# PSUM bank reassignment in the pipelined RWKV chunk scan (triangular inverse levels, row Gram product, state update)

A Trainium2 kernel in raw Bass, reviewed for correctness before it was run.

## The reference

~~~python
import jax, jax.numpy as jnp
from jax import lax
import numpy as np
D_MODEL = 1024
BATCH = 1
SEQ = 1024
DEPTH = 1
DEC_BATCH = 8
DEC_SEQ = 8
PAST_LEN = 8192
PAGE_SIZE = 128
MIX_WIDTH = D_MODEL
C_CONV = MIX_WIDTH // 2
C_RWKV = MIX_WIDTH - C_CONV
HEAD_DIM = 64
N_HEADS = C_RWKV // HEAD_DIM
CONV_WIDTH = 31
D_DECAY_LORA = 64
D_AAA_LORA = 64
D_GATE_LORA = 128
D_SHIFT = 3 * C_RWKV + D_DECAY_LORA + D_AAA_LORA + D_GATE_LORA
D_IN = 2 * C_CONV + D_SHIFT
N_EXPERT_GROUPS = 4
EXPERTS_PER_GROUP = 8
TOP_K = 2
D_EXPERT = 256
RMS_EPS = 1e-6
LN_EPS = 1e-5
GN_EPS = 64e-5
RWKV_SPLITS = (C_RWKV, 2 * C_RWKV, 3 * C_RWKV, 3 * C_RWKV + D_DECAY_LORA,
               3 * C_RWKV + D_DECAY_LORA + D_AAA_LORA)
kernel_name = "hymba_conformer_rwkv7_hiermoe_step"
def rmsnorm(x, g):
    xf = x.astype(jnp.float32)
    y = xf * lax.rsqrt(jnp.mean(xf * xf, axis=-1, keepdims=True) + RMS_EPS)
    return (y * g.astype(jnp.float32)).astype(x.dtype)
def conv_mixer(u, conv_buf, conv_w, conv_b, ln_g, ln_b):
    val, gate = jnp.split(u, 2, axis=-1)
    h = val * jax.nn.sigmoid(gate)
    hx = jnp.concatenate([conv_buf.astype(h.dtype), h], axis=1)
    out = lax.conv_general_dilated(
        hx, conv_w.astype(hx.dtype)[:, None, :], window_strides=(1,), padding='VALID',
        dimension_numbers=('NWC', 'WIO', 'NWC'), feature_group_count=C_CONV) + conv_b
    new_buf = hx[:, -(CONV_WIDTH - 1):]
    of = out.astype(jnp.float32)
    mu = jnp.mean(of, axis=-1, keepdims=True)
    var = jnp.mean(jnp.square(of - mu), axis=-1, keepdims=True)
    of = (of - mu) * lax.rsqrt(var + LN_EPS) * ln_g.astype(jnp.float32) + ln_b.astype(jnp.float32)
    return jax.nn.silu(of).astype(u.dtype), new_buf
def wkv_step(S, inp):
    r_t, w_t, k_t, v_t, kk_t, a_t = inp
    sa = jnp.einsum('bhvk,bhk->bhv', S, -kk_t)
    S = (S * w_t[:, :, None, :] + sa[..., None] * (kk_t * a_t)[:, :, None, :]
         + v_t[..., None] * k_t[:, :, None, :])
    y = jnp.einsum('bhvk,bhk->bhv', S, r_t)
    return S, y
def rwkv_mixer(z, shift_buf, wkv_state, mu_shift, w0, w_decay_up, a0, w_aaa_up, w_gate_up,
               k_k, k_a, r_k, gn_g, gn_b):
    B, T, _ = z.shape
    f32 = jnp.float32
    z_prev = jnp.concatenate([shift_buf[:, None, :].astype(z.dtype), z[:, :-1]], axis=1)
    zs = z + (z_prev - z) * mu_shift
    new_shift = z[:, -1]
    r, k, v, wl, al, gl = jnp.split(zs, RWKV_SPLITS, axis=-1)
    w_log = -jax.nn.softplus(-(w0 + jnp.tanh(wl) @ w_decay_up).astype(f32)) - 0.5
    decay = jnp.exp(-jnp.exp(w_log))
    a = jax.nn.sigmoid((a0 + al @ w_aaa_up).astype(f32))
    g = jax.nn.sigmoid(gl) @ w_gate_up
    def heads(t):
        return t.astype(f32).reshape(B, T, N_HEADS, HEAD_DIM)
    kk = heads(k * k_k)
    kk = kk / jnp.maximum(jnp.sqrt(jnp.sum(kk * kk, axis=-1, keepdims=True)), 1e-12)
    k_mod = k.astype(f32) * (1.0 + (a - 1.0) * k_a.astype(f32))
    r_h, k_h, v_h, w_h, a_h = heads(r), heads(k_mod), heads(v), heads(decay), heads(a)
    xs = tuple(jnp.moveaxis(t, 1, 0) for t in (r_h, w_h, k_h, v_h, kk, a_h))
    S_final, y = lax.scan(wkv_step, wkv_state.astype(f32), xs)
    y = jnp.moveaxis(y, 0, 1)
    mu = jnp.mean(y, axis=-1, keepdims=True)
    var = jnp.mean(jnp.square(y - mu), axis=-1, keepdims=True)
    y_n = ((y - mu) * lax.rsqrt(var + GN_EPS)).reshape(B, T, C_RWKV)
    y_n = y_n * gn_g.astype(f32) + gn_b.astype(f32)
    bonus = jnp.sum(r_h * k_h * r_k.astype(f32).reshape(N_HEADS, HEAD_DIM), axis=-1,
                    keepdims=True) * v_h
    out = (y_n + bonus.reshape(B, T, C_RWKV)) * g.astype(f32)
    return out.astype(z.dtype), new_shift, S_final.astype(wkv_state.dtype)
def hier_moe(x, w_rg, b_rg, w_re, b_re, w_eg, w_eu, w_ed):
    B, T, D = x.shape
    xt = x.reshape(-1, D)
    g_logits = (xt @ w_rg + b_rg).astype(jnp.float32)
    g_prob = jax.nn.softmax(g_logits, axis=-1)
    g_idx = jnp.argmax(g_logits, axis=-1)
    e_logits = (xt @ w_re + b_re).astype(jnp.float32).reshape(-1, N_EXPERT_GROUPS, EXPERTS_PER_GROUP)
    e_in = jnp.take_along_axis(e_logits, g_idx[:, None, None], axis=1)[:, 0]
    top_vals, top_idx = lax.top_k(e_in, TOP_K)
    p_group = jnp.take_along_axis(g_prob, g_idx[:, None], axis=1)
    top_w = jax.nn.softmax(top_vals, axis=-1) * p_group
    comb_e = jnp.sum(jax.nn.one_hot(top_idx, EXPERTS_PER_GROUP, dtype=jnp.float32)
                     * top_w[..., None], axis=1)
    combine = comb_e[:, None, :] * jax.nn.one_hot(g_idx, N_EXPERT_GROUPS, dtype=jnp.float32)[:, :, None]
    y = jnp.zeros_like(xt)
    for gi in range(N_EXPERT_GROUPS):
        hg = jnp.einsum('nd,edf->nef', xt, w_eg[gi])
        hu = jnp.einsum('nd,edf->nef', xt, w_eu[gi])
        h = jax.nn.silu(hg) * hu * combine[:, gi, :, None].astype(xt.dtype)
        y = y + jnp.einsum('nef,efd->nd', h, w_ed[gi])
    return y.reshape(B, T, D)
def layer(x, conv_buf, shift_buf, wkv_state, lp):
    (norm1_g, w_in, conv_w, conv_b, conv_ln_g, conv_ln_b, mu_shift, w0, w_decay_up, a0,
     w_aaa_up, w_gate_up, k_k, k_a, r_k, gn_g, gn_b, w_out, norm2_g, w_router_group,
     b_router_group, w_router_expert, b_router_expert, w_exp_gate, w_exp_up, w_exp_down) = lp
    xn = rmsnorm(x, norm1_g)
    proj = xn @ w_in
    conv_out, new_conv = conv_mixer(proj[..., :2 * C_CONV], conv_buf, conv_w, conv_b,
                                    conv_ln_g, conv_ln_b)
    rwkv_out, new_shift, new_wkv = rwkv_mixer(proj[..., 2 * C_CONV:], shift_buf, wkv_state,
                                              mu_shift, w0, w_decay_up, a0, w_aaa_up,
                                              w_gate_up, k_k, k_a, r_k, gn_g, gn_b)
    h = x + jnp.concatenate([conv_out, rwkv_out], axis=-1) @ w_out
    h = h + hier_moe(rmsnorm(h, norm2_g), w_router_group, b_router_group, w_router_expert,
                     b_router_expert, w_exp_gate, w_exp_up, w_exp_down)
    return h, new_conv, new_shift, new_wkv
def setup_inputs(seed: int = 0) -> dict:
    key = jax.random.key(seed)
    ks = iter(jax.random.split(key, 40))
    f32 = jnp.float32
    def nrm(shape, scale):
        return jax.random.normal(next(ks), shape, f32) * scale
    L, G, E = DEPTH, N_EXPERT_GROUPS, EXPERTS_PER_GROUP
    return {
        "x_prompt": nrm((BATCH, SEQ, D_MODEL), 1.0),
        "x_sample": nrm((DEC_BATCH, DEC_SEQ, D_MODEL), 1.0),
        "state_conv": nrm((L, DEC_BATCH, CONV_WIDTH - 1, C_CONV), 0.5),
        "state_shift": nrm((L, DEC_BATCH, D_SHIFT), 1.0),
        "state_wkv": nrm((L, DEC_BATCH, N_HEADS, HEAD_DIM, HEAD_DIM), 0.1),
        "norm1_g": 1.0 + nrm((L, D_MODEL), 0.02),
        "w_in": nrm((L, D_MODEL, D_IN), D_MODEL ** -0.5),
        "conv_w": nrm((L, CONV_WIDTH, C_CONV), CONV_WIDTH ** -0.5),
        "conv_b": nrm((L, C_CONV), 0.02),
        "conv_ln_g": 1.0 + nrm((L, C_CONV), 0.02),
        "conv_ln_b": nrm((L, C_CONV), 0.02),
        "mu_shift": jax.random.uniform(next(ks), (L, D_SHIFT), f32),
        "w0": jax.random.uniform(next(ks), (L, C_RWKV), f32, -5.0, 1.0),
        "w_decay_up": nrm((L, D_DECAY_LORA, C_RWKV), 0.5 * D_DECAY_LORA ** -0.5),
        "a0": nrm((L, C_RWKV), 0.1),
        "w_aaa_up": nrm((L, D_AAA_LORA, C_RWKV), 0.5 * D_AAA_LORA ** -0.5),
        "w_gate_up": nrm((L, D_GATE_LORA, C_RWKV), D_GATE_LORA ** -0.5),
        "k_k": 0.85 + nrm((L, C_RWKV), 0.02),
        "k_a": 1.0 + nrm((L, C_RWKV), 0.02),
        "r_k": nrm((L, C_RWKV), 0.1),
        "gn_g": 1.0 + nrm((L, C_RWKV), 0.02),
        "gn_b": nrm((L, C_RWKV), 0.02),
        "w_out": nrm((L, MIX_WIDTH, D_MODEL), MIX_WIDTH ** -0.5),
        "norm2_g": 1.0 + nrm((L, D_MODEL), 0.02),
        "w_router_group": nrm((L, D_MODEL, G), D_MODEL ** -0.5),
        "b_router_group": nrm((L, G), 0.01),
        "w_router_expert": nrm((L, D_MODEL, G * E), D_MODEL ** -0.5),
        "b_router_expert": nrm((L, G * E), 0.01),
        "w_exp_gate": nrm((L, G, E, D_MODEL, D_EXPERT), D_MODEL ** -0.5),
        "w_exp_up": nrm((L, G, E, D_MODEL, D_EXPERT), D_MODEL ** -0.5),
        "w_exp_down": nrm((L, G, E, D_EXPERT, D_MODEL), D_EXPERT ** -0.5),
        "norm_f_g": 1.0 + nrm((D_MODEL,), 0.02),
    }
def reference(x_prompt, x_sample, state_conv, state_shift, state_wkv, norm1_g, w_in, conv_w,
              conv_b, conv_ln_g, conv_ln_b, mu_shift, w0, w_decay_up, a0, w_aaa_up, w_gate_up,
              k_k, k_a, r_k, gn_g, gn_b, w_out, norm2_g, w_router_group, b_router_group,
              w_router_expert, b_router_expert, w_exp_gate, w_exp_up, w_exp_down, norm_f_g):
    B = x_prompt.shape[0]
    dt = x_prompt.dtype
    h_p, h_s = x_prompt, x_sample
    conv_p, shift_p, wkv_p, conv_s, shift_s, wkv_s = [], [], [], [], [], []
    for l in range(DEPTH):
        lp = (norm1_g[l], w_in[l], conv_w[l], conv_b[l], conv_ln_g[l], conv_ln_b[l], mu_shift[l],
              w0[l], w_decay_up[l], a0[l], w_aaa_up[l], w_gate_up[l], k_k[l], k_a[l], r_k[l],
              gn_g[l], gn_b[l], w_out[l], norm2_g[l], w_router_group[l], b_router_group[l],
              w_router_expert[l], b_router_expert[l], w_exp_gate[l], w_exp_up[l], w_exp_down[l])
        h_p, c, s, w = layer(h_p,
                             jnp.zeros((B, CONV_WIDTH - 1, C_CONV), dt),
                             jnp.zeros((B, D_SHIFT), dt),
                             jnp.zeros((B, N_HEADS, HEAD_DIM, HEAD_DIM), dt), lp)
        conv_p.append(c); shift_p.append(s); wkv_p.append(w)
        h_s, c, s, w = layer(h_s, state_conv[l], state_shift[l], state_wkv[l], lp)
        conv_s.append(c); shift_s.append(s); wkv_s.append(w)
    y_prompt = rmsnorm(h_p, norm_f_g)
    y_sample = rmsnorm(h_s, norm_f_g)
    return (y_prompt, y_sample, jnp.stack(conv_p), jnp.stack(shift_p), jnp.stack(wkv_p),
            jnp.stack(conv_s), jnp.stack(shift_s), jnp.stack(wkv_s))
_drawn_inputs = setup_inputs
def setup_inputs(seed=0):
    import zlib
    import numpy as np
    out = dict(_drawn_inputs(seed))
    spreads = {}
    factors = {'conv_ln_b': 9.32,
     'k_k': 14.599,
     'gn_g': 4.613,
     'gn_b': 12.202,
     'b_router_group': 9.47,
     'b_router_expert': 15.106,
     'norm_f_g': 8.397,
     'conv_b': 4.013,
     'conv_ln_g': 5.733,
     'norm2_g': 3.707}
    for name, (base, spread) in spreads.items():
        noise = np.random.default_rng([zlib.crc32(name.encode()), seed]).standard_normal(out[name].shape)
        drawn = base * np.exp(spread * noise) if base else spread * noise
        out[name] = __import__('jax').numpy.asarray(drawn.astype(out[name].dtype))
    for name, factor in factors.items():
        out[name] = (out[name] * factor).astype(out[name].dtype)
    return out
~~~

## The kernel before

This version failed with a data race:

~~~text
PsumBankConflict: PSUM bank conflict (core 0): DVE READ(ps) and the earlier PE WRITE(ps) both use PSUM bank 4, partitions 0-31, and nothing orders them: the earlier instruction is PE instruction #806 and engine DVE is only synchronized with PE instructions through #799. Two engines may not access one 2048-byte PSUM bank within the same 32-partition quadrant at the same time, reads included and whether or not their bytes overlap (here partitions 0-63 on PE and 0-127 on DVE): the bank is one single-ported RAM per partition and the hardware does not arbitrate. On trn2 the NEFF runs to completion and NRT reports TRAINIUM_NC_ERROR_TYPE_PSUM_COLLISION (NRT_EXEC_COMPLETED_WITH_ERR, code 1004), a colliding read can return corrupted data and a colliding Activation or DVE write is mostly dropped; measured for every pairing of a PE write, an Activation read or write and a DVE read or write in one block, clean across quadrants and across banks. Order the two with a semaphore wait, or put them on different banks. (neuron-cc's scheduler fences such pairs, in a pass concourse does not run; Tile serializes the accesses to each PSUM bank.)
Prior Instruction I-3898 :  PE Matmult out=[dt.float32@ps_set+2496:[[4096, 64], [1, 64]]] in=[dt.float32@arena_set+34680:[[46864, 64], [1, 64]], dt.float32@arena_set+45432:[[46864, 64], [1, 64]]] start_tensor_calc=True stop_tensor_calc=True tile_size=(64, 64) tile_position=(0, 0) 
[cut]
~~~

Parts that the change does not touch are left out, as marked.

~~~python
from contextlib import ExitStack
import numpy as np
import concourse.bass as bass
from concourse import mybir
F32 = mybir.dt.float32
U32 = mybir.dt.uint32
ALU = mybir.AluOpType
ACT = mybir.ActivationFunctionType
AX = mybir.AxisListType
P = 128
D = 1024
DC = D // P
SEQ = 1024
SB, ST = 8, 8
NS = SB * ST
N = SEQ + NS
NT = SEQ // P + 1
C = 512
CT = C // P
HD = 64
W = 31
HB = W - 1
DS = 1792
ZT = DS // P
MT = (2 * C + DS) // P
NG, EG = 4, 8
NE = NG * EG
F = 256
TOPK = 2
UT = 4
HS = P // 2
RW = 4
NUNIT = NE + (N * TOPK - NE) // HS
NUP = -(-NUNIT // UT) * UT
RMS_EPS, LN_EPS, GN_EPS = 1e-6, 1e-5, 64e-5
LOGW = -float(np.exp(-0.5))
BIG = 1.0e30
HXW = HB + SEQ + SB * (HB + ST)
ZW = 1 + SEQ + SB * (1 + ST)
LV = 6
LV8 = 3
PR = {}
# ... lines 43 to 45 left out
NPR = sum(c for _, c in PR.values())
VAL, GATE, RR, KK, VV, WA, GL = 0, 4, 8, 12, 16, 20, 21
ORDER = [t for c in range(CT) for t in (GATE + c, VAL + c)] + [WA, GL] + [KK + c for c in range(CT)] \
    + [RR + c for c in range(CT)] + [VV + c for c in range(CT)]
NCONV = 2 * CT
def rows_of(i):
    return P if i < NT - 1 else NS
def hybrid_decoder_step(nc, x_prompt, x_sample, state_conv, state_shift, state_wkv, norm1_g, w_in, conv_w, conv_b,
# ... lines 54 to 58 left out
    with ctx:
        def sb(name, shape, dt=F32):
            return ctx.enter_context(nc.sbuf_tensor(name, shape, dt))
        def sem(name):
            return ctx.enter_context(nc.semaphore(name))
        xn2_rows = nc.dram_tensor("xn2_rows", (N, D), F32, kind="Internal").ap()
        y_rows = nc.dram_tensor("y_rows", (N * TOPK, D), F32, kind="Internal").ap()
# ... lines 66 to 91 left out
        ARENA = 46864
# ... lines 93 to 102 left out
        O_ZS = 0
        O_XN = O_ZS + ZT * N
        O_R1 = O_XN + DC * N
        O_HX = O_R1
        O_WIN = O_HX + CT * HXW
        O_XR = O_WIN + 6 * DC * P
        O_CO = O_XR + 5 * D
        O_EX = O_CO + CT * N
# ... lines 111 to 118 left out
        O_LD = O_CO
# ... lines 120 to 126 left out
        ps = ctx.enter_context(nc.psum_tensor("ps", [P, 8, 512], F32))
# ... lines 128 to 131 left out
        TG = [(0, 3), (3, 6), (6, SB)]
        SK = HB + ST
# ... lines 134 to 147 left out
        TL = CT * P
        AR = [take(CT, 2, P) for _ in range(3)]
        vtok = [take(2, CT, 64) for _ in range(2)]
        btok = [take(2, CT, 64) for _ in range(2)]
        assert off[0] == O_HX + 10 * C
        off[0] += NS
# ... lines 154 to 158 left out
        MM = take(2, CT, 64)
# ... lines 160 to 162 left out
        XX = take(2, 2, CT, 64)
        XF = take(2, CT, 64)
        assert off[0] <= O_XR
        off[0] = O_EX
        PT = take(2, CT, 64)
        SS = [take(CT, 64) for _ in range(2)]
        RHS, UU = take(CT, 64), take(CT, 64)
        ktok = [gain[:, c * C:(c + 1) * C].rearrange("p (c h n) -> p c h n", c=2, h=CT) for c in range(2)]
        GK = [late[:, 0:2 * C].rearrange("p (c h e n) -> p c h e n", c=2, h=CT, e=2),
              at(O_ZS + WA0 * N, 2, CT, 2, 64)]
# ... lines 173 to 177 left out
        assert off[0] <= O_R1
        V8.append(XX[:, 1, :, :, :].rearrange("p e h n -> p (e h n)").rearrange("p (b n) -> p b n", b=SB))
        U8 = [t.rearrange("p h n -> p (h n)").rearrange("p (b n) -> p b n", b=SB) for t in (e_ex, e_neg)]
        s_stage = AR[0][:, 0:2, :, :].rearrange("p h e n -> p (h e n)")
        S_IN, S_NEW, S_OUT = (7, 3, 5, 7), (5, 6, 7, 5), (0, 2, 0, 2)
# ... lines 183 to 199 left out
        O_RT = O_ZS + NT * D + 2 * D
        NCOL = NUP // 2
# ... lines 202 to 216 left out
        O_OH = off[0]
# ... lines 218 to 245 left out
        WSZ = 3 * DC * F
# ... lines 247 to 252 left out
        O_W = off[0]
# ... lines 254 to 261 left out
        YS = 3
# ... lines 263 to 299 left out
        NL = 2 * (LV - 1)
        rhs_psum, rhs_done, u_psum, u_done = (sem(n) for n in ("rhs_psum", "rhs_done", "u_psum", "u_done"))
        s_psum, s_sum, s_done, y_psum, y_done = (sem(n) for n in ("s_psum", "s_sum", "s_done", "y_psum", "y_done"))
        def conv_tile(i, r):
            return co[:, :, i * P:i * P + r]
# ... lines 305 to 367 left out
        def _(sp):
            def load_x(i):
                if i >= 3:
                    sp.wait_ge(xn_done, i - 2)
                src = x_prompt[0, i * P:(i + 1) * P, :] if i < NT - 1 else x_sample.rearrange("b t d -> (b t) d")
                sp.dma_start(x_in[i % 3][0:rows_of(i), :], src).then_inc(x_loaded[i % 3], 16)
            load_x(0)
            sp.dma_start(gain[:, :], norm1_g[0, :].partition_broadcast(P)).then_inc(gain1_in, 16)
# ... lines 376 to 429 left out
            for i in range(NT):
                r = rows_of(i)
                if i >= 3:
                    sp.wait_ge(h_done, i - 2)
                src = x_prompt[0, i * P:(i + 1) * P, :] if i < NT - 1 else x_sample.rearrange("b t d -> (b t) d")
                sp.dma_start(xres[i % 3][0:r, :], src).then_inc(x_loaded[i % 3], 16)
                if i >= 2:
                    j = i - 2
# ... lines 438 to 444 left out
            def load_gate_up(e):
                for part, w in enumerate((w_exp_gate, w_exp_up)):
                    src = w[0].rearrange("g e (p c) n -> (g e) p (c n)", c=DC)
                    sp.dma_start(wring[:, e % RW, part * DC * F:(part + 1) * DC * F], src[e])\
                        .then_inc(wgu_in[e % RW], 16)
            def load_down(e):
                src = w_exp_down[0].rearrange("g e (c p) n -> (g e) p c n", c=2)
                sp.dma_start(wring[:, e % RW, 2 * DC * F:].rearrange("p (c n) -> p c n", c=2), src[e])\
                    .then_inc(wd_in[e % RW], 16)
            def expert_arrived(e):
# ... lines 455 to 502 left out
        N_TABLES = 18
        @block.gpsimd
        def _(pool):
# ... lines 506 to 581 left out
            pool.wait_ge(decay_done, NT)
            pool.memset(SS[0], 0.0).then_inc(s_done, 1)
            def first_xt(j):
                nc_, r = chunks_of(j), 0
                pool.wait_ge(pt_done, j + 1)
                pool.tensor_tensor(XX[:, 0:nc_, 1, :, :], PT[:, 0:nc_, :, :],
                                   mask_lv0t[:, :].unsqueeze(1).unsqueeze(1).broadcast_to([P, nc_, CT, 64]), ALU.mult)\
                    .then_inc(xt1_done, 1)
            def scaled_r_k(j):
# ... lines 591 to 625 left out
            def gather(u, s):
# ... lines 627 to 629 left out
                pool.indirect_dma_start(out=xg[s], out_offset=None, in_=xn2_rows,
                                        in_offset=bass.IndirectOffsetOnAxis(ap=g_idx[s][:, :], axis=0),
                                        bounds_check=N - 1, oob_is_err=False).then_inc(xg_in[s], 16)
            def scatter(u, turn, j):
                pool.wait_ge((ye_act, ye_dve)[j % 2], 2 * turn + j // 2 + 1)
# ... lines 635 to 637 left out
                pool.indirect_dma_start(out=y_halves, out_offset=bass.IndirectOffsetOnAxis(ap=s_idx[j][:, :], axis=0),
                                        in_=ye[j], in_offset=None, bounds_check=2 * N * TOPK - 1, oob_is_err=False)\
                    .then_inc(ye_out[j], 16)
            def pool_step(turn, j, left):
# ... lines 642 to 654 left out
        def _(act):
# ... lines 656 to 727 left out
                act.activation(ksq, nkk[:, hp, :], ACT.Square).then_inc(ksq_done, 1)
            act.wait_ge(knorm_part, CT)
            act.activation(knorm[0:8, :], banks(0, 3)[0:8, 0:N], ACT.Sqrt).then_inc(knorm_root, 1)
            for c in range(CT):
                act.wait_ge(cdev_done, c + 1)
                act.wait_ge(knorm_part, CT)
                if c:
                    act.wait_ge(cvar_part, c)
                act.activation(conv_sq, co[:, c, :], ACT.Square).then_inc(csq_done, 1)
            act.wait_ge(cvar_done, 1)
            for v in conv_rstd:
                ins = act.activation(v, v, ACT.Sqrt)
            ins.then_inc(cstd_done, 1)
            def exps(j):
                r = tokens_of(j)
                if r == P:
                    cum = ps[:, 0:2, :].rearrange("p b (h e n) -> p (b h) e n", h=2, e=2)
                else:
                    cum = banks(0).rearrange("p (h e n) -> p h e n", h=CT, e=2)
                act.wait_ge(c_psum, j + 1)
                if j:
                    act.wait_ge(prod_done, j)
                    act.wait_ge(prod2_done, j)
                act.activation(e_neg[:, :, 0:r], cum[:, :, 0, :], ACT.Exp, scale=-1.0)
                act.activation(e_ex[:, :, 0:r], cum[:, :, 1, :], ACT.Exp)
                act.activation(e_in[:, :, 0:r], cum[:, :, 0, :], ACT.Exp).then_inc(e_done, 1)
            def tok_copy(j, m, dst, b):
                act.wait_ge(tok_psum, 3 * j + m + 1)
                if j >= 2:
                    act.wait_ge(y_psum, 2 * (j - 1))
                nc_ = chunks_of(j)
                act.activation(dst[j % 2][:, 0:nc_, :, :], banks(b)[:, 0:nc_ * CT * 64].rearrange(
                    "p (c h n) -> p c h n", c=nc_, h=CT), ACT.Copy).then_inc(tok_done, 1)
            def x_copies(j, k):
                for c in range(chunks_of(j)):
                    act.wait_ge(xx_psum, level_count(j, k, c))
                    if k < levels_of(j):
                        src = banks(5 + c).rearrange("p (e h n) -> p e h n", e=2, h=CT)
                        act.activation(XX[:, c, :, :, :], src, ACT.Copy).then_inc(x_done, 1)
                    else:
                        src = banks(5 + c)[:, 256:512].rearrange("p (h n) -> p h n", h=CT)
                        act.activation(XF[:, c, :, :], src, ACT.Copy).then_inc(x_done, 1)
            def rhs_copy(n):
                act.wait_ge(rhs_psum, n + 1)
                act.activation(RHS, banks(7)[:, 0:CT * 64].rearrange("p (h n) -> p h n", h=CT), ACT.Copy)\
                    .then_inc(rhs_done, 1)
            def u_copy(n):
                act.wait_ge(u_psum, n + 1)
                act.activation(UU, banks(7)[:, 0:CT * 64].rearrange("p (h n) -> p h n", h=CT), ACT.Copy)\
                    .then_inc(u_done, 1)
            def y_copy(i, c, b):
                act.wait_ge(y_psum, 2 * i + c + 1)
                act.wait_ge(ln_done, i + 1)
                act.activation(yT[:, i, :, c * 64:c * 64 + 64], banks(b)[:, 0:CT * 64].rearrange(
                    "p (h n) -> p h n", h=CT), ACT.Copy).then_inc(y_done, 1)
            def conv_sigmoid(i):
                r = tokens_of(i)
                act.wait_ge(c_psum, i + 1)
                act.wait_ge(ln_step, 4 * i + 4)
                act.activation(conv_sig(i, r), conv_tile(i, r), ACT.Sigmoid).then_inc(ln_sig, 1)
            exps(0)
            for j in range(NT):
                i = j - 1
                if j:
                    rhs_copy(2 * i)
                tok_copy(j, 0, vtok, 0)
                tok_copy(j, 1, btok, 1)
                if j:
                    u_copy(2 * i)
                x_copies(j, 1)
                tok_copy(j, 2, ktok, 0)
                x_copies(j, 2)
                if j:
                    y_copy(i, 0, 2)
                    rhs_copy(2 * i + 1)
                if j < NT - 1:
                    x_copies(j, 3)
                    exps(j + 1)
# ... lines 806 to 907 left out
        def _(pe):
# ... lines 909 to 955 left out
            def tail(step, dst, srcs):
                if step:
                    pe.wait_ge(tail_copied, step)
                else:
                    pe.wait_ge(last_done, ZT)
                    pe.wait_ge(hx_ready, CT)
                for j, src in enumerate(srcs):
                    ins = pe.transpose(dst[0:src.shape[1], j * P:(j + 1) * P], src, ident[:, :])
                ins.then_inc(tail_psum, 1)
            for h in range(2):
# ... lines 966 to 1019 left out
            def cumulate(j):
# ... lines 1021 to 1026 left out
                        ins = pe.matmul(banks(hp // 2)[:, hp % 2 * 256:hp % 2 * 256 + 256],
                                        sgw[:, j, hp * P:(hp + 1) * P], tri_cum.rearrange(
                                            "p e c t -> p (e c t)"), start=True, stop=True)
                    else:
                        ins = pe.matmul(banks(0)[:, hp * P:hp * P + P], sgw[0:r, j, hp * P:(hp + 1) * P],
                                        tri_cum8[:, :, :].rearrange("p e t -> p (e t)"), start=True, stop=True)
                ins.then_inc(c_psum, 1)
            def heads(dst, lhs, rhs, first=True, last=True, alone=False):
                for hp in range(CT):
                    for p in (0, 64):
                        h = slice(p, p + 64)
                        ins = pe.matmul(dst[h, hp * 64:hp * 64 + 64], lhs[h, hp, :], rhs[h, hp, :],
                                        start=alone or (first and hp == 0), stop=alone or last, skip_group_check=True)
                return ins
            def to_tokens(j, b, src):
                for c in range(chunks_of(j)):
                    for hp in range(CT):
                        for p in (0, 64):
                            h = slice(p, p + 64)
                            ins = pe.matmul(banks(b)[h, (c * CT + hp) * 64:(c * CT + hp + 1) * 64],
                                            src[h, hp, c * 64:c * 64 + 64], ident[h, h], start=True, stop=True)
                ins.then_inc(tok_psum, 1)
            def gram(j, lhs, done):
                for c in range(chunks_of(j)):
                    t = slice(c * 64, c * 64 + 64)
                    for hp in range(CT):
                        for p in (0, 64):
                            h = slice(p, p + 64)
                            ins = pe.matmul(banks(2 + c)[h, hp * P:(hp + 1) * P], lhs[h, hp, t],
                                            AR[j % 3][h, hp, :, t], start=True, stop=True)
                ins.then_inc(done, 1)
            def gram_rows(j):
                for c in range(chunks_of(j)):
                    t = slice(c * 64, c * 64 + 64)
                    for hp in range(CT):
                        for p in (0, 64):
                            h = slice(p, p + 64)
                            ins = pe.matmul(banks(4)[h, (c * CT + hp) * 64:(c * CT + hp + 1) * 64],
                                            AR[j % 3][h, hp, 0, t], bt[h, hp, t], start=True, stop=True)
                ins.then_inc(gl_psum, 1)
            def level_y(j, k):
                for c in range(chunks_of(j)):
                    if k == 1:
                        pe.wait_ge(x1_done, j + 1)
                    else:
                        pe.wait_ge(x_done, level_count(j, k - 1, c))
                    heads(banks(4)[:, c * 256:c * 256 + 256], PT[:, c, :, :], XX[:, c, 0, :, :], alone=True)\
                        .then_inc(yl_psum, 1)
            def level_x(j, k):
                for c in range(chunks_of(j)):
                    if k == 1:
                        pe.wait_ge(xt1_done, j + 1)
                    pe.wait_ge(mm_done, level_count(j, k, c))
                    if k < levels_of(j):
                        heads(banks(5 + c)[:, 0:256], XX[:, c, 1, :, :], MM[:, c, :, :], alone=True)
                    heads(banks(5 + c)[:, 256:512], MM[:, c, :, :], XX[:, c, 1, :, :], alone=True)\
                        .then_inc(xx_psum, 1)
            def chain_rhs(i, c):
                n = 2 * i + c
                pe.wait_ge(s_done, n + 1)
                pe.wait_ge(u_done, n)
                if c == 0:
                    pe.wait_ge(gk_done, i + 1)
                    pe.wait_ge(tok_done, 3 * i + 3)
                heads(banks(7)[:, 0:256], GK[i % 2][:, c, :, 0, :], vtok[i % 2][:, c, :, :], last=False)
                heads(banks(7)[:, 0:256], AR[i % 3][:, :, 0, c * 64:c * 64 + 64], SS[n % 2], first=False)\
                    .then_inc(rhs_psum, 1)
            def chain_u(i, c):
                n = 2 * i + c
                pe.wait_ge(rhs_done, n + 1)
                if c == 0:
                    pe.wait_ge(x_done, level_count(i, levels_of(i), chunks_of(i) - 1))
                heads(banks(7)[:, 0:256], XF[:, c, :, :], RHS, alone=True).then_inc(u_psum, 1)
            def chain_s(i, c):
                n = 2 * i + c
                pe.wait_ge(u_done, n + 1)
                heads(banks(7)[:, 256:512], ktok[i % 2][:, c, :, :], vtok[i % 2][:, c, :, :], last=False)
                heads(banks(7)[:, 256:512], btok[i % 2][:, c, :, :], UU, first=False).then_inc(s_psum, 1)
            def chain_y(i, c):
                n = 2 * i + c
                t = slice(c * 64, c * 64 + 64)
                pe.wait_ge(gk_done, i + 2)
                dst = banks(2 + c)[:, 0:256]
                heads(dst, SS[n % 2], AR[i % 3][:, :, 1, t], last=False)
                heads(dst, vtok[i % 2][:, c, :, :], GK[i % 2][:, c, :, 1, :], first=False, last=False)
                heads(dst, UU, GB1[i % 2][:, c, :, :], first=False).then_inc(y_psum, 1)
            cumulate(0)
            for j in range(NT):
                i = j - 1
                r = tokens_of(j)
                pe.wait_ge(prod_done, j + 1)
                pe.wait_ge(prod2_done, j + 1)
                if j:
                    pe.wait_ge(gk_done, j)
                    pe.wait_ge(y_done, 2 * j - 2)
                gram(j, bt, gb_psum)
                gram_rows(j)
                if j:
                    chain_rhs(i, 0)
                to_tokens(j, 0, zs[:, V0:V0 + CT, j * P:j * P + r])
                to_tokens(j, 1, bt)
                level_y(j, 1)
                if j:
                    chain_u(i, 0)
                pe.wait_ge(gb_done, j + 1)
                gram(j, kt, gk_psum)
                level_x(j, 1)
                pe.wait_ge(tok_done, 3 * j + 1)
                to_tokens(j, 0, kt)
                if j:
                    chain_s(i, 0)
                level_y(j, 2)
                if j:
                    chain_y(i, 0)
                level_x(j, 2)
                if j < NT - 1:
                    level_y(j, 3)
                if j:
                    chain_rhs(i, 1)
                if j < NT - 1:
                    level_x(j, 3)
                    cumulate(j + 1)
                    level_y(j, 4)
                if j:
                    chain_u(i, 1)
                if j < NT - 1:
                    level_x(j, 4)
                if j:
                    chain_s(i, 1)
                if j < NT - 1:
                    level_y(j, 5)
                if j:
                    chain_y(i, 1)
                if j < NT - 1:
                    level_x(j, 5)
            i8, n8 = NT - 1, 2 * (NT - 1)
            pe.wait_ge(s_done, n8 + 1)
            pe.wait_ge(tok_done, 3 * NT)
            for hp in range(CT):
                ins = pe.transpose(banks(0)[0:64, hp * P:(hp + 1) * P], SS[0][:, hp, :], ident[:, :])
            ins.then_inc(fin_psum, 1)
            pe.wait_ge(s_loaded, 32 * CT)
# ... lines 1169 to 1179 left out
            q8 = i8 % 2
            heads(banks(2)[:, 0:256], GK[q8][:, 0, :, 0, :], vtok[q8][:, 0, :, :], last=False)
            for hp in range(CT):
                rhs = banks(2)[:, hp * 64:hp * 64 + 64]
                for b in range(SB):
                    for p in (0, 64):
                        ins = pe.matmul(rhs[p:p + 64, :], A8[hp][p:p + 64, b, :], S8[hp][p:p + 64, b, :], start=False,
                                        stop=(b == SB - 1), skip_group_check=True)
            ins.then_inc(rhs_psum, 1)
            for hp in range(CT):
                for p in (0, 64):
                    y = banks(4)[p:p + 64, hp * 64:hp * 64 + 64]
                    pe.matmul(y, vtok[q8][p:p + 64, 0, hp, :], GK[q8][p:p + 64, 0, hp, 1, :], start=(hp == 0),
                              stop=False, skip_group_check=True)
                    for b in range(SB):
                        pe.matmul(y[:, b * ST:(b + 1) * ST], S8[hp][p:p + 64, b, :],
                                  AR[i8 % 3][p:p + 64, hp, 1, b * ST:(b + 1) * ST], start=False, stop=False,
                                  skip_group_check=True)
            pe.wait_ge(rhs_done, n8 + 1)
            heads(banks(3)[:, 0:256], XF[:, 0, :, :], RHS, alone=True).then_inc(u_psum, 1)
            pe.wait_ge(u_done, n8 + 1)
            heads(banks(4)[:, 0:256], UU, GB1[q8][:, 0, :, :], first=False).then_inc(y_psum, 1)
            def new_states(hp):
                pe.wait_ge(uv8_done, hp + 1)
                if hp == 3:
                    pe.wait_ge(s8_done, 1)
                for p in (0, 64):
                    h = slice(p, p + 64)
                    pe.matmul(banks(S_NEW[hp])[h, :], btok[q8][h, 0, hp, :], U8[hp % 2][h, :, :].rearrange(
                        "p b n -> p (b n)"), start=True, stop=False)
                    ins = pe.matmul(banks(S_NEW[hp])[h, :], ktok[q8][h, 0, hp, :], V8[hp % 2][h, :, :].rearrange(
                        "p b n -> p (b n)"), start=False, stop=True)
                ins.then_inc(s_psum, 1)
            def states_back(hp):
                pe.wait_ge(s8_done, hp + 1)
# ... lines 1215 to 1227 left out
            pe.wait_ge(s8_done, CT)
            def over_tokens(dst, lhs, hp, src=None, **flags):
                for n0 in range(0, N, 512):
                    n1 = min(n0 + 512, N)
                    if src is not None:
                        rhs = src[:, n0:n1]
                    elif n1 < N:
                        rhs = yT[:, n0 // P:n1 // P, hp, :]
# ... lines 1236 to 1301 left out
            rk = banks(7)
            pe.matmul(rk[:, 0:(NT + 1) * NE], ones[:, :], r_cum.rearrange("p i e -> p (i e)"), start=True, stop=False,
                      skip_group_check=True)
            pe.matmul(rk[:, 0:NT * NE], before[:, :], r_m.rearrange("p i e -> p (i e)"), start=False, stop=True,
                      skip_group_check=True).then_inc(rank_psum, 1)
            for k in range(TOPK):
# ... lines 1308 to 1360 left out
        def _(dve):
# ... lines 1362 to 1418 left out
            def conv(n):
                for _ in range(n):
# ... lines 1421 to 1427 left out
                    dst_p, dst_s = co[:, c, 0:SEQ], co[:, c, SEQ:N].rearrange("p (b t) -> p b t", b=SB)
                    for m, (dst, src) in enumerate(((dst_p, src_p), (dst_s, src_s))):
                        if k == 0:
                            bias = prm[:, PR["conv_b"][0] + c:PR["conv_b"][0] + c + 1]
                            dve.tensor_scalar(dst, src, w, bias, ALU.mult, ALU.add).then_inc(conv_tap, 1)
                        else:
                            dve.wait_ge(conv_tap, 2 * j + m - 1)
                            dve.scalar_tensor_tensor(out=dst, in0=src, scalar=w, in1=dst, op0=ALU.mult,
                                                     op1=ALU.add).then_inc(conv_tap, 1)
                    done[0] += 1
# ... lines 1438 to 1486 left out
                dve.tensor_tensor(kka[:, hp, :], nkk[:, hp, :], iclr[hp % 2], ALU.mult)
                dve.wait_ge(dve_chain, step[0])
                dve.tensor_tensor(zs[:, K0 + hp, :], zs[:, K0 + hp, :], kmul, ALU.mult).then_inc(kprep_done, 1)
                dve.wait_ge(kprep_done, hp + 1)
            dve.wait_ge(knorm_root, 1)
            link(dve.tensor_scalar(knorm[0:8, :], knorm[0:8, :], 1e-12, None, ALU.max))
            dve.reciprocal(knorm[0:8, :], knorm[0:8, :]).then_inc(knorm_done, 1)
            for hp in range(CT):
                dve.wait_ge(kback_psum, hp + 1)
                kb = banks(3 * (hp % 2), 3)[:, 0:N]
                dve.tensor_tensor(kka[:, hp, :], kka[:, hp, :], kb, ALU.mult)
                dve.scalar_tensor_tensor(out=nkk[:, hp, :], in0=nkk[:, hp, :], scalar=-1.0, in1=kb, op0=ALU.mult,
                                         op1=ALU.mult).then_inc(kk_done, 1)
            dve.wait_ge(cmean_psum, 1)
            dve.wait_ge(kprep_done, CT)
            for c in range(CT):
                dve.tensor_tensor(co[:, c, :], co[:, c, :], banks(0, 3)[:, 0:N], ALU.subtract).then_inc(cdev_done, 1)
            dve.wait_ge(cvar_part, CT)
            var = banks(3, 3)[:, 0:N]
            for v, src in zip(conv_rstd, (var[:, 0:SEQ], var[:, SEQ:N])):
                ins = dve.tensor_scalar(v, src, LN_EPS, None, ALU.add)
            ins.then_inc(cvar_done, 1)
            def scaled_a_b(j):
                r = tokens_of(j)
                dve.wait_ge(e_done, j + 1)
                if j >= 3:
                    dve.wait_ge(y_psum, 2 * (j - 2))
                dve.tensor_tensor(AR[j % 3][:, :, 0, 0:r], nkk[:, :, j * P:j * P + r], e_ex[:, :, 0:r], ALU.mult)
                if j >= 1:
                    dve.wait_ge(tok_psum, 3 * j - 1)
                dve.tensor_tensor(bt[:, :, 0:r], kka[:, :, j * P:j * P + r], e_neg[:, :, 0:r], ALU.mult)\
                    .then_inc(prod_done, 1)
            def over(m, nc_):
                return m.unsqueeze(1).unsqueeze(1).broadcast_to([P, nc_, CT, 64])
            def first_level(j, mask):
                nc_ = chunks_of(j)
                gb = ps[:, 2:2 + nc_, :].rearrange("p c (h e n) -> p c h e n", h=CT, e=2)
                gl = banks(4)[:, 0:nc_ * 256].rearrange("p (c h n) -> p c h n", c=nc_, h=CT)
                dve.wait_ge(gb_psum, j + 1)
                link(dve.tensor_tensor(PT[:, 0:nc_], gb[:, :, :, 0, :], over(mask[:, 0, :], nc_), ALU.mult))
                dve.tensor_tensor(PT[:, 0:nc_], PT[:, 0:nc_], over(eye2, nc_), ALU.add).then_inc(pt_done, 1)
                dve.wait_ge(gl_psum, j + 1)
                link(dve.tensor_tensor(MM[:, 0:nc_], gl, over(mask_l0, nc_), ALU.mult))
                dve.tensor_tensor(XX[:, 0:nc_, 0], MM[:, 0:nc_], over(eye2, nc_), ALU.add).then_inc(x1_done, 1)
                if j >= 2:
                    dve.wait_ge(y_psum, 2 * (j - 1))
                dve.tensor_tensor(GB1[j % 2][:, 0:nc_], gb[:, :, :, 1, :], over(mask[:, 1, :], nc_), ALU.mult)\
                    .then_inc(gb_done, 1)
            def masked_k(j, mask):
                nc_ = chunks_of(j)
                dve.wait_ge(gk_psum, j + 1)
                dve.tensor_tensor(GK[j % 2][:, 0:nc_].rearrange("p c h e n -> p (c h) (e n)"),
                                  ps[:, 2:2 + nc_, :].rearrange("p c (h n) -> p (c h) n", h=CT),
                                  mask.rearrange("p e n -> p (e n)").unsqueeze(1).broadcast_to([P, nc_ * CT, P]),
                                  ALU.mult).then_inc(gk_done, 1)
            def level_masks(j, k):
                for c in range(chunks_of(j)):
                    dve.wait_ge(yl_psum, level_count(j, k, c))
                    dve.tensor_tensor(MM[:, c], banks(4)[:, c * 256:c * 256 + 256].rearrange("p (h n) -> p h n", h=CT),
                                      mask_lv[:, k, :].unsqueeze(1).broadcast_to([P, CT, 64]), ALU.mult)\
                        .then_inc(mm_done, 1)
            def new_state(i, c):
                n = 2 * i + c
                dve.wait_ge(s_psum, n + 1)
                dve.tensor_tensor(SS[1 - n % 2], banks(7)[:, 256:512].rearrange("p (h n) -> p h n", h=CT), SS[n % 2],
                                  ALU.add).then_inc(s_sum, 1)
                dve.wait_ge(s_sum, n + 1)
                dve.tensor_tensor(SS[1 - n % 2], SS[1 - n % 2], e_last[i % 3][:, :, c:c + 1].broadcast_to([P, CT, 64]),
                                  ALU.mult).then_inc(s_done, 1)
            dve.wait_ge(cstd_done, 1)
            def conv_norm(i, s):
                r = tokens_of(i)
                if s:
                    dve.wait_ge(ln_step, 4 * i + s)
                v = conv_tile(i, r)
                rstd = conv_rstd[0][:, i * P:i * P + P] if r == P else conv_rstd[1]
                g0, b0 = PR["ln_g"][0], PR["ln_b"][0]
                if s == 0:
                    ins = dve.reciprocal(rstd, rstd)
                elif s == 1:
                    ins = dve.tensor_tensor(v, v, rstd.unsqueeze(1).broadcast_to([P, CT, r]), ALU.mult)
                elif s == 2:
                    ins = dve.tensor_tensor(v, v, prm[:, g0:g0 + CT].unsqueeze(2).broadcast_to([P, CT, r]), ALU.mult)
                else:
                    ins = dve.tensor_tensor(v, v, prm[:, b0:b0 + CT].unsqueeze(2).broadcast_to([P, CT, r]), ALU.add)
                ins.then_inc(ln_step, 1)
            def conv_swish(i):
                r = tokens_of(i)
                dve.wait_ge(ln_sig, i + 1)
                v = conv_tile(i, r)
                dve.tensor_tensor(v, v, conv_sig(i, r), ALU.mult).then_inc(ln_done, 1)
            link(dve.tensor_tensor(eye2, ident[:, 0:64], ident[:, 64:128], ALU.add))
            link(dve.tensor_tensor(mask_l0, mask_lv[:, 0, :], eye2, ALU.subtract))
            scaled_a_b(0)
            for j in range(NT - 1):
                first_level(j, mask_ar)
                level_masks(j, 1)
                masked_k(j, mask_ar)
                conv_norm(j, 0)
                if j:
                    new_state(j - 1, 0)
                level_masks(j, 2)
# ... lines 1589 to 1612 left out
            dve.wait_ge(u_psum, n8 + 1)
            dve.tensor_copy(UU, banks(3)[:, 0:CT * 64].rearrange("p (h n) -> p h n", h=CT)).then_inc(u_done, 1)
            dve.wait_ge(u_done, n8 + 1)
            dve.wait_ge(tok_done, 3 * NT)
            def u_v_rows(hp):
                if hp >= 2:
                    dve.wait_ge(s_psum, n8 + hp - 1)
                rows = rowmask[:, :].unsqueeze(2).broadcast_to([P, SB, 64])
                dve.tensor_tensor(U8[hp % 2], UU[:, hp, :].unsqueeze(1).broadcast_to([P, SB, 64]), rows, ALU.mult)
                dve.tensor_tensor(V8[hp % 2], vtok[i8 % 2][:, 0, hp, :].unsqueeze(1).broadcast_to([P, SB, 64]), rows, ALU.mult)\
                    .then_inc(uv8_done, 1)
            def sample_state(hp):
                dve.wait_ge(s_psum, n8 + hp + 1)
                link(dve.tensor_tensor(S8[hp], banks(S_NEW[hp]).rearrange("p (b n) -> p b n", b=SB), S8[hp], ALU.add))
                dve.tensor_tensor(S8[hp], S8[hp], e_in[:, hp, 0:64].rearrange("p (b t) -> p b t", b=SB)[:, :, ST - 1]
# ... lines 1628 to 1721 left out
            def last_dim(v, n):
                return v.unsqueeze(len(v.shape)).broadcast_to([*v.shape, n])
            def first(out, values, top, n, key):
                TT(key, values, last_dim(top, n), ALU.is_equal)
                TT(key, key, r_desc[:, EG - n:].unsqueeze(1).broadcast_to([P, NT, n]), ALU.mult)
# ... lines 1727 to 1729 left out
            dve.wait_ge(iota_done, 1)
            gl, el = lg[:, :, 0:NG], lg[:, :, NG:]
            RED(r_gmax, gl, ALU.max)
            first(r_g1, gl, r_gmax, NG, r_key4)
            dve.tensor_tensor(r_gd, gl, last_dim(r_gmax, NG), ALU.subtract).then_inc(softmax_in, 1)
            TT(r_e4, el.rearrange("p i (g e) -> p i g e", g=NG), last_dim(r_g1, EG), ALU.mult)
            RED(r_es, r_e4.rearrange("p i g e -> p i e g"), ALU.add)
            RED(r_m1, r_es, ALU.max)
            first(r_o[:, 0], r_es, r_m1, EG, r_key8)
            link(dve.scalar_tensor_tensor(out=r_es, in0=r_o[:, 0], scalar=-BIG, in1=r_es, op0=ALU.mult, op1=ALU.add))
            RED(r_m2, r_es, ALU.max)
            first(r_o[:, 1], r_es, r_m2, EG, r_key8)
            dve.tensor_tensor(r_ex, r_m2, r_m1, ALU.subtract).then_inc(softmax_in, 1)
            dve.wait_ge(softmax_done, 1)
# ... lines 1744 to 1823 left out
            def copy_xg(pair, s):
                dve.wait_ge(xT_psum, 2 * NT + pair + 1)
                dve.tensor_copy(xgT[s][:, 4:8, :], banks(3).rearrange("p (c n) -> p c n", c=4)).then_inc(xT_dve, 1)
            def copy_gate_up(v, j, first=False):
                need = dve.value_load(unit_need[0:1, bass.ds(v, 1)], min_val=1, max_val=NE)
                slot = dve.value_load(unit_slot[0:1, bass.ds(v, 1)], min_val=0, max_val=RW - 1)
                if not first:
                    dve.wait_ge(gu_psum, v - 1)
                dve.wait_ge(expert_here, need)
# ... lines 1833 to 1856 left out
            copy_xg(0, 0)
            copy_gate_up(0, 0, first=True)
            copy_gate_up(1, 1, first=True)
            hidden(0, 0)
            copy_xg(1, 1)
# ... lines 1862 to 1896 left out
_INS = ['x_prompt', 'x_sample', 'state_conv', 'state_shift', 'state_wkv', 'norm1_g', 'w_in', 'conv_w', 'conv_b',
# ... lines 1898 to 1900 left out
_OUTS = [((1, SEQ, D), 'float32'), ((SB, ST, D), 'float32'), ((1, 1, HB, C), 'float32'), ((1, 1, DS), 'float32'),
         ((1, 1, 2 * CT, HD, HD), 'float32'), ((1, SB, HB, C), 'float32'), ((1, SB, DS), 'float32'),
         ((1, SB, 2 * CT, HD, HD), 'float32')]
def kernel(**inputs):
# ... lines 1905 to 1907 left out
    from concourse.bass_utils import run_bass_kernel_spmd as _run
    nc = _bacc.Bacc("TRN2", target_bir_lowering=False, num_devices=1)
    arrays, args = {}, []
    for name in _INS:
        a = _np.ascontiguousarray(inputs[name])
        arrays[f"in_{name}_dram"] = a
        args.append(nc.dram_tensor(f"in_{name}_dram", a.shape, _mybir.dt.from_np(a.dtype), kind="ExternalInput").ap())
    for i, (shape, dtype) in enumerate(_OUTS):
        dt = _mybir.dt.from_np(_np.dtype(dtype))
        args.append(nc.dram_tensor(f"out_{i}_dram", shape, dt, kind="ExternalOutput").ap())
# ... lines 1918 to 1921 left out
~~~

## The change

The change gives each of a tile's two chunks its own PSUM bank for the inverse levels. `level_y` and `level_x` of chunk `c` now share bank `4 + c`, so PE can work on one chunk while DVE or ACT reads the other. The row Gram product moves to bank 6 and shares it with the state update, which leaves bank 7 to the right-hand-side and solve steps. One extra `s_done` wait before `gram_rows` keeps the row Gram product from overwriting a state update that is still being read.

~~~diff
--- before.py
+++ after.py
@@ -761,12 +761,12 @@
             def x_copies(j, k):
                 for c in range(chunks_of(j)):
                     act.wait_ge(xx_psum, level_count(j, k, c))
                     if k < levels_of(j):
-                        src = banks(5 + c).rearrange("p (e h n) -> p e h n", e=2, h=CT)
+                        src = banks(4 + c).rearrange("p (e h n) -> p e h n", e=2, h=CT)
                         act.activation(XX[:, c, :, :, :], src, ACT.Copy).then_inc(x_done, 1)
                     else:
-                        src = banks(5 + c)[:, 256:512].rearrange("p (h n) -> p h n", h=CT)
+                        src = banks(4 + c)[:, 256:512].rearrange("p (h n) -> p h n", h=CT)
                         act.activation(XF[:, c, :, :], src, ACT.Copy).then_inc(x_done, 1)
             def rhs_copy(n):
                 act.wait_ge(rhs_psum, n + 1)
                 act.activation(RHS, banks(7)[:, 0:CT * 64].rearrange("p (h n) -> p h n", h=CT), ACT.Copy)\
@@ -1060,27 +1060,27 @@
                     t = slice(c * 64, c * 64 + 64)
                     for hp in range(CT):
                         for p in (0, 64):
                             h = slice(p, p + 64)
-                            ins = pe.matmul(banks(4)[h, (c * CT + hp) * 64:(c * CT + hp + 1) * 64],
+                            ins = pe.matmul(banks(6)[h, (c * CT + hp) * 64:(c * CT + hp + 1) * 64],
                                             AR[j % 3][h, hp, 0, t], bt[h, hp, t], start=True, stop=True)
                 ins.then_inc(gl_psum, 1)
             def level_y(j, k):
                 for c in range(chunks_of(j)):
                     if k == 1:
                         pe.wait_ge(x1_done, j + 1)
                     else:
                         pe.wait_ge(x_done, level_count(j, k - 1, c))
-                    heads(banks(4)[:, c * 256:c * 256 + 256], PT[:, c, :, :], XX[:, c, 0, :, :], alone=True)\
+                    heads(banks(4 + c)[:, 0:256], PT[:, c, :, :], XX[:, c, 0, :, :], alone=True)\
                         .then_inc(yl_psum, 1)
             def level_x(j, k):
                 for c in range(chunks_of(j)):
                     if k == 1:
                         pe.wait_ge(xt1_done, j + 1)
                     pe.wait_ge(mm_done, level_count(j, k, c))
                     if k < levels_of(j):
-                        heads(banks(5 + c)[:, 0:256], XX[:, c, 1, :, :], MM[:, c, :, :], alone=True)
-                    heads(banks(5 + c)[:, 256:512], MM[:, c, :, :], XX[:, c, 1, :, :], alone=True)\
+                        heads(banks(4 + c)[:, 0:256], XX[:, c, 1, :, :], MM[:, c, :, :], alone=True)
+                    heads(banks(4 + c)[:, 256:512], MM[:, c, :, :], XX[:, c, 1, :, :], alone=True)\
                         .then_inc(xx_psum, 1)
             def chain_rhs(i, c):
                 n = 2 * i + c
                 pe.wait_ge(s_done, n + 1)
@@ -1099,10 +1099,10 @@
                 heads(banks(7)[:, 0:256], XF[:, c, :, :], RHS, alone=True).then_inc(u_psum, 1)
             def chain_s(i, c):
                 n = 2 * i + c
                 pe.wait_ge(u_done, n + 1)
-                heads(banks(7)[:, 256:512], ktok[i % 2][:, c, :, :], vtok[i % 2][:, c, :, :], last=False)
-                heads(banks(7)[:, 256:512], btok[i % 2][:, c, :, :], UU, first=False).then_inc(s_psum, 1)
+                heads(banks(6)[:, 0:256], ktok[i % 2][:, c, :, :], vtok[i % 2][:, c, :, :], last=False)
+                heads(banks(6)[:, 0:256], btok[i % 2][:, c, :, :], UU, first=False).then_inc(s_psum, 1)
             def chain_y(i, c):
                 n = 2 * i + c
                 t = slice(c * 64, c * 64 + 64)
                 pe.wait_ge(gk_done, i + 2)
@@ -1119,8 +1119,10 @@
                 if j:
                     pe.wait_ge(gk_done, j)
                     pe.wait_ge(y_done, 2 * j - 2)
                 gram(j, bt, gb_psum)
+                if j >= 2:
+                    pe.wait_ge(s_done, 2 * (j - 1) + 1)
                 gram_rows(j)
                 if j:
                     chain_rhs(i, 0)
                 to_tokens(j, 0, zs[:, V0:V0 + CT, j * P:j * P + r])
@@ -1520,9 +1522,9 @@
                 return m.unsqueeze(1).unsqueeze(1).broadcast_to([P, nc_, CT, 64])
             def first_level(j, mask):
                 nc_ = chunks_of(j)
                 gb = ps[:, 2:2 + nc_, :].rearrange("p c (h e n) -> p c h e n", h=CT, e=2)
-                gl = banks(4)[:, 0:nc_ * 256].rearrange("p (c h n) -> p c h n", c=nc_, h=CT)
+                gl = banks(6)[:, 0:nc_ * 256].rearrange("p (c h n) -> p c h n", c=nc_, h=CT)
                 dve.wait_ge(gb_psum, j + 1)
                 link(dve.tensor_tensor(PT[:, 0:nc_], gb[:, :, :, 0, :], over(mask[:, 0, :], nc_), ALU.mult))
                 dve.tensor_tensor(PT[:, 0:nc_], PT[:, 0:nc_], over(eye2, nc_), ALU.add).then_inc(pt_done, 1)
                 dve.wait_ge(gl_psum, j + 1)
@@ -1541,15 +1543,15 @@
                                   ALU.mult).then_inc(gk_done, 1)
             def level_masks(j, k):
                 for c in range(chunks_of(j)):
                     dve.wait_ge(yl_psum, level_count(j, k, c))
-                    dve.tensor_tensor(MM[:, c], banks(4)[:, c * 256:c * 256 + 256].rearrange("p (h n) -> p h n", h=CT),
+                    dve.tensor_tensor(MM[:, c], banks(4 + c)[:, 0:256].rearrange("p (h n) -> p h n", h=CT),
                                       mask_lv[:, k, :].unsqueeze(1).broadcast_to([P, CT, 64]), ALU.mult)\
                         .then_inc(mm_done, 1)
             def new_state(i, c):
                 n = 2 * i + c
                 dve.wait_ge(s_psum, n + 1)
-                dve.tensor_tensor(SS[1 - n % 2], banks(7)[:, 256:512].rearrange("p (h n) -> p h n", h=CT), SS[n % 2],
+                dve.tensor_tensor(SS[1 - n % 2], banks(6)[:, 0:256].rearrange("p (h n) -> p h n", h=CT), SS[n % 2],
                                   ALU.add).then_inc(s_sum, 1)
                 dve.wait_ge(s_sum, n + 1)
                 dve.tensor_tensor(SS[1 - n % 2], SS[1 - n % 2], e_last[i % 3][:, :, c:c + 1].broadcast_to([P, CT, 64]),
                                   ALU.mult).then_inc(s_done, 1)
~~~

## The check

The check is the build for the chip, then a run in the instruction-level simulator with its race detector on. The run must end, and the outputs must be finite and agree with the reference within bounds. The ways it can end:

A. it passes
B. a data race: two accesses to the same memory (SBUF, PSUM or DRAM) that nothing orders, a PSUM bank conflict among them
C. a semaphore race: a wait that different increments can meet, or an increment or clear that is not ordered with a wait and can change what the wait sees
D. deadlock or hang: instructions wait on each other for ever, whether the build finds the cycle, the simulator stops, or the run times out
E. NaN or inf turns up in an output or on the way
F. wrong values: finite, but they differ from the reference by more than the check allows
G. a read of memory that was never written or still holds another tile's data, or an access out of bounds
H. the build refuses the kernel: no space, an operand or instruction that the hardware rules do not allow, or a check of the builder such as low-precision accumulation
I. the chip stops the program with an error

## The review, before the run

**The reported conflict.** The failing write ends at float 2496 + 63 of the row, which is bank 4, columns 448–511. That is `level_y` chunk 1, head pair 3. DVE was reading chunk 0 of the same bank. With `banks(4 + c)[:, 0:256]` the two chunks are in banks 4 and 5, so this pair is gone.

**Banks 4 and 5 inside one tile.**
- `level_y(j,k)` writes and DVE reads after `yl_psum`.
- `level_x(j,k)` waits `mm_done` for the same level and chunk before writing.
- ACT reads after `xx_psum`, and `level_y(j,k+1)` waits `x_done` at `level_count(j, k - 1, c)` in its own terms.
- Every handover inside a tile is therefore closed.

**Banks 4 and 5 between tiles.** This place deserves the least trust.
- The last reader for tile j-1 is ACT's `x_copies(j-1, 5)`, which reads `banks(4 + c)[:, 256:512]` into `XF`.
- The next writer is PE's `level_y(j, 1)`, whose only wait is `pe.wait_ge(x1_done, j + 1)`. The columns differ, but the bank and partitions are the same, so order is required.
- The wait on the last `x_done` is in `chain_u(i, 0)`, and PE issues that after `level_y(j, 1)`. In the old layout the first write to the level-x banks was `level_x(j, 1)`, which comes after `chain_u`. Moving `level_y` into that bank puts a write ahead of the wait.

Other paths at j = 1 are as follows.
- `prod_done` 2 and `prod2_done` 2 reach ACT through `exps(1)`. ACT issues that right after `x_copies(0, 3)`, before levels 4 and 5.
- `tok_done` 3 is `tok_copy(0, 2)`, earlier still.
- `y_done` 0 and `u_done` 0 order nothing.
- `s_done` 1 is the Pool memset.
- `x1_done` 2 carries DVE's knowledge through `first_level(1)`. At j = 1 that function's only waits on another engine are on PE's `gb_psum` and `gl_psum`.

The one remaining path is through the omitted schedule. It needs `conv_sigmoid(0)` after `x_copies(0, 5)` on ACT, and `conv_swish(0)` before `first_level(1)` on DVE. The visible DVE loop head does not establish this. A swish deferred into the next tile, or a sigmoid placed before level 5, leaves the pair unordered. The detector asks for synchronization, so a long gap in time does not help.

**Bank 6.**
- `gram_rows(j)` is read in `first_level`. `x1_done` follows that read through `link`, and PE waits it before `chain_s(j-1, 0)`.
- `chain_s(i,0)` to `chain_s(i,1)` is covered by `s_done` 2i+2 in `chain_rhs(i,1)`.
- `chain_s(j-2,1)` to `gram_rows(j)` needs `s_done` 2(j-2)+3 = 2(j-1)+1, exactly the new wait. At j = 1 no earlier `chain_s` exists, so `if j >= 2` is right.

**Deadlock.** The new threshold equals the one `chain_rhs(j-1,0)` already demanded. DVE runs `level_masks(j,1)` directly after `first_level(j)`, and that depends on the older wait. So `new_state(j-2,1)` must already come before `first_level(j)`, and the earlier wait adds no cycle.

**Bank 7.** Only `chain_rhs` and `chain_u` write it and only ACT reads it in the loop. `u_done` n and `rhs_done` n+1 close both handovers.

**Accumulation bits.** `chain_s` runs its two `heads` calls back to back in bank 6. The Trainium skill's PSUM page says a first matmul clears the bank's bits for its quadrants. The clearing matmuls at head pair 0 cover both partition halves, and no other group is open in that bank. The level products use `alone=True` and accumulate nothing.

**Tail.**
- Bank 6 in `S_NEW` follows `s_done` 17.
- Bank 5 follows the `x_done` wait of `chain_u(7,0)`.
- Bank 4 for `y` must follow `x_copies(8,2)`. `y_done` 16 would cover it, and a wait of that kind is needed for bank 3 anyway, but those lines are omitted.

**Shapes and numerics.** The slices keep their widths (256 or 512 columns, one bank each). Every writer and reader pair was moved together, so the values should be unchanged.

The old run stopped early in the scan, so later stages are also unproven under the detector.

Chances: A 0.22, B 0.66, C 0.02, D 0.03, E 0.01, F 0.03, G 0.01, H 0.01, I 0.01.

Forecast: B

## The result

The version failed with a data race.

~~~text
PsumBankConflict: PSUM bank conflict (core 0): PE WRITE(ps) and the earlier Activation READ(ps) both use PSUM bank 4, partitions 0-31, and nothing orders them: the earlier instruction is Activation instruction #138 and engine PE is only synchronized with Activation instructions through #137. Two engines may not access one 2048-byte PSUM bank within the same 32-partition quadrant at the same time, reads included and whether or not their bytes overlap (here partitions 0-127 on Activation and 0-63 on PE): the bank is one single-ported RAM per partition and the hardware does not arbitrate. On trn2 the NEFF runs to completion and NRT reports TRAINIUM_NC_ERROR_TYPE_PSUM_COLLISION (NRT_EXEC_COMPLETED_WITH_ERR, code 1004), a colliding read can return corrupted data and a colliding Activation or DVE write is mostly dropped; measured for every pairing of a PE write, an Activation read or write and a DVE read or write in one block, clean across quadrants and across banks. Order the two with a semaphore wait, or put them on different banks. (neuron-cc's scheduler fences such pairs, in a pass concourse does not run; Tile serializes the accesses to each PSUM bank.)
Prior Instruction I-1890 : ACT Activation wait:S[xx_psum]>=9 out=[dt.float32@arena_set+35000:[[46864, 128], [1, 256]]] in=[dt.float32@ps_set+2304:[[4096, 128], [1, 256]], 0, 1, 0] func=ActivationFunctionType.Copy  update:S[x_done]++1
Current Instruction I-4257 :  PE Matmult wait:S[x1_done]>=2 out=[dt.float32@ps_set+2048:[[4096, 64], [1, 64]]] in=[dt.float32@arena_set+33976:[[46864, 64], [1, 64]], dt.float32@arena_set+44984:[[46864, 64], [1, 64]]] start_tensor_calc=True stop_tensor_calc=True tile_size=(64, 64) tile_position=(0, 0) 
~~~

## The repair

A later version passed the same check. Against the failing version:

~~~diff
--- before.py
+++ after.py
@@ -172,19 +172,19 @@
               at(O_ZS + WA0 * N, 2, CT, 2, 64)]
         s_raw = [at(O_XN + hp * SB * P, SB, P)[0:64, :, :] for hp in range(CT)]
         off[0] = O_XN + CT * SB * P
         S8 = [take(SB, 64) for _ in range(CT)]
         A8 = [take(SB, 64) for _ in range(CT)]
         V8 = [take(SB, 64)]
         assert off[0] <= O_R1
         V8.append(XX[:, 1, :, :, :].rearrange("p e h n -> p (e h n)").rearrange("p (b n) -> p b n", b=SB))
         U8 = [t.rearrange("p h n -> p (h n)").rearrange("p (b n) -> p b n", b=SB) for t in (e_ex, e_neg)]
-        s_stage = AR[0][:, 0:2, :, :].rearrange("p h e n -> p (h e n)")
+        s_stage = MM.rearrange("p c h n -> p (c h n)")
         S_IN, S_NEW, S_OUT = (7, 3, 5, 7), (5, 6, 7, 5), (0, 2, 0, 2)
         gn_sq = at(O_HX, N)
         gn_bonus = at(O_HX + N, N)
         gn_rstd = at(O_HX + 2 * N, N)
         wout = at(O_XN, DC, D)
         xres = [at(O_HX + s * D, D) for s in range(3)]
         hres = at(O_ZS, NT, D)
         off[0] = O_ZS + NT * D
         xn2 = [take(D) for _ in range(2)]
@@ -1062,18 +1062,19 @@
                         for p in (0, 64):
                             h = slice(p, p + 64)
                             ins = pe.matmul(banks(6)[h, (c * CT + hp) * 64:(c * CT + hp + 1) * 64],
                                             AR[j % 3][h, hp, 0, t], bt[h, hp, t], start=True, stop=True)
                 ins.then_inc(gl_psum, 1)
             def level_y(j, k):
                 for c in range(chunks_of(j)):
                     if k == 1:
                         pe.wait_ge(x1_done, j + 1)
+                        pe.wait_ge(x_done, NL * j)
                     else:
                         pe.wait_ge(x_done, level_count(j, k - 1, c))
                     heads(banks(4 + c)[:, 0:256], PT[:, c, :, :], XX[:, c, 0, :, :], alone=True)\
                         .then_inc(yl_psum, 1)
             def level_x(j, k):
                 for c in range(chunks_of(j)):
                     if k == 1:
                         pe.wait_ge(xt1_done, j + 1)
                     pe.wait_ge(mm_done, level_count(j, k, c))
~~~

## Which parts matter

Each of these was run through the same check:

- only the part of the repair at lines 181 to 181 (from `s_stage = AR[0][:, 0:2, :, :].rearrange("p h e n -> p (h e n)")`) of the failing version: failed with a data race, as before
- only the part of the repair at lines 1071 to 1071 (from `else:`) of the failing version: failed with a data race ("RaceCondition: Single-core race (core 0) / WRITE(arena) without proper synchronization with prior op READ(arena) that updates fin_stored to 16, but this WRITE only waited on fin_stored >= 0. The prior op is SDMA packets on HWDGE queue of SP (qSPDynamicHW) engines 0,1,2,3,4,5,6,7,8,9,10,11,12,13,14,15 (#69 on engine 0). / Prior Instruction I-147 :  SP DMACopy wait:S[fin_copied]>=1 out=[dt.float32@out_4_dram_set:[[64, 64], [8192, 4], [1, 64]]] in=[dt.float32@arena_set+23936:[[46864, 64], [128, 4], [1, 64]]] queue=qSPDynamicHW mode=Copy oob_is_err=True cce_")

## Why

**The pair.** The stopped write is `out=[dt.float32@ps_set+2048`, and 2048 / 512 floats is bank 4, column 0. It waits `x1_done>=2`, so in `pe.wait_ge(x1_done, j + 1)` j is 1: this is `level_y(1, 1)`, chunk 0. The earlier read is `ps_set+2304`, bank 4 columns 256 to 511, after `xx_psum>=9`. A full tile makes NL = 2 * (6 - 1) = 10 counts, two per level, so 9 is level 5, chunk 0 of tile 0. That is the last-level copy in `x_copies(0, 5)`, from `banks(4 + c)[:, 256:512]` into `XF`.

**Why nothing orders them.** The change put `level_y` and `level_x` of a chunk in the same bank. Before it, the last-level result was in bank 5 + c, and the next PE write there was `level_x(1, 1)`. That call comes after `chain_u(0, 0)`, which waits `x_done` at `level_count(i, levels_of(i), chunks_of(i) - 1)`, that is 10. Now the first write to the bank in tile 1 is `level_y(j, 1)`, and PE's code has it before `chain_u(i, 0)`.

At that point PE's newest direct wait on `x_done` is 8, from `level_y(0, 5)`. The `tok_done` 3 that `chain_rhs(0, 0)` waits for stands for an earlier ACT copy, and `y_done` at 2 * 1 - 2 = 0 orders nothing. `x1_done` 2 comes from DVE, and the tool shows that it carries no knowledge of the copy: PE knows ACT only through #137, and the copy is #138. The columns do not overlap, but the rule goes by bank and quadrant.

**The repair.** `pe.wait_ge(x_done, NL * j)` at `k == 1` makes PE wait for all 10 copies of each earlier tile before the first write of the next to banks 4 and 5. At j = 1 it asks for 10, the value `chain_u(0, 0)` already asked for, only earlier. At j = 0 it asks for 0. It adds no cycle, as the pass of the full repair shows; the copies need `level_x(j - 1, 5)`, which PE has issued already. This is a real ordering, so it cures the conflict.

**The other line.** Changing `s_stage` alone leaves the run failing as before, so it has no part in this fault. The wait alone lets the run go on to a second race, which the `s_stage` line is there to remove. The DMA that raises `fin_stored` may still be reading `arena_set+23936` for `out_4_dram` when a later write arrives that waited only on `fin_stored >= 0`.

The place can be worked out: N = 1088, and O_HX = 14 * 1088 + 8 * 1088 = 23936. The assertion `off[0] == O_HX + 10 * C` fits `AR[0]` starting there (3 * 1024 + 1024 + 1024 = 5120), and `s_stage` was a view of its first 512 floats. `gn_sq = at(O_HX, N)` and `xres[0]` start at the same float. `MM` is also 512 floats long and lies past `O_HX + 10 * C`, clear of both. Each line alone fails and both together pass, so both are needed.

**Not settled.** The message for the second race is cut before the writing instruction, so `gn_sq`, `xres[0]` or another buffer cannot be told apart. The diff did not touch `s_stage`; whether the version before it would have met this race after its own conflict was not run. Whether later trips were ordered by `y_done` depends on omitted lines.

## On a chip

It could do harm. The Trainium skill's PSUM page says that a PE write and a ScalarE read in one bank and quadrant at the same time raise `PSUM_COLLISION` (status 1004), and that a colliding reader mostly gets wrong data, which here would land in `XF`. Whether the two really overlap in time was not run; PE has Gram and transposing matmuls to issue first, but nothing guarantees the gap.

## The review in hindsight

The forecast was B, and the review named the very pair that the tool stopped. The deciding step was to ask, for the bank that two steps now share, who reads it last in one tile and who writes it first in the next: "Moving `level_y` into that bank puts a write ahead of the wait." It then checked other paths to ACT with numbers at j = 1: `exps(1)` before level 5, `tok_done` 3 too early, `y_done` 0 empty. It left a route through omitted schedule lines open, and gave a pass 0.22. The run showed that route does not order the pair.

There is one gap. The review said later stages were "also unproven"; it looked at the tail's PSUM banks but not at its SBUF buffers. The printed lines show `s_stage` on `AR[0]`, with `gn_sq = at(O_HX, N)` and `xres` at the offset where the assertion on `off[0]` suggests `AR[0]` starts. Working out that overlap could have raised the question of what orders the `out_4_dram` store against the next write there, which became the second race.

## What to carry to other kernels

When a change moves two steps of a pipelined loop into one PSUM bank, pair the last reader of one trip with the first writer of the next, whatever columns they use. A wait that protected the old bank may still be in the program, but after the new first write; compare its place in the engine's code order. Do this on the first trips with real numbers, where a count such as `2 * j - 2` is still 0. After a first race is cured, look for others in stages that no run has reached, such as a buffer reused while a store DMA may still be reading it.
